# Start of the kernel: the load of x in two pieces, and the mean of squares of the first norm from pair sums

A Trainium2 kernel in raw Bass, reviewed for correctness before it was run.

## The reference

~~~python
import jax, jax.numpy as jnp
from jax import lax
import numpy as np
D_MODEL = 1024
BATCH = 1
SEQ = 256
DEPTH = 2
GRID_W = 64
CTX_LEN = 256
N_MIXERS = 3
MOD_CHUNKS = 6
NORM_EPS = 1e-6
SGU_CHUNK = 128
SGU_WIDTH = 2 * D_MODEL
SGU_GROUPS = 8
SGU_GROUP_DIM = SGU_WIDTH // SGU_GROUPS
POOL_WINDOWS = (2, 4, 8, 16)
POOL_WIDTH = D_MODEL
POOL_GROUPS = len(POOL_WINDOWS)
POOL_GROUP_DIM = POOL_WIDTH // POOL_GROUPS
HEAD_DIM = 128
N_Q_HEADS = D_MODEL // HEAD_DIM
N_KV_HEADS = 2
Q_PER_KV = N_Q_HEADS // N_KV_HEADS
AXIS_DIM = HEAD_DIM // 2
ROPE_THETA = 10000.0
ATTN_BLOCK = 128
PEER_HEADS = 8
PEER_KEYS = 128
PEER_EXPERTS = PEER_KEYS * PEER_KEYS
PEER_TOPK = 16
PEER_QDIM = 256
PEER_HALF = PEER_QDIM // 2
PEER_CHUNK = 128
kernel_name = 'hybrid_diffusion_sgu_pool_gqa_peer'
def _rmsnorm(x, gain):
    xf = x.astype(jnp.float32)
    y = xf * lax.rsqrt(jnp.mean(xf * xf, axis=-1, keepdims=True) + NORM_EPS)
    return (y * gain.astype(jnp.float32)).astype(x.dtype)
def _modulate(x, gain, shift, scale):
    return _rmsnorm(x, gain) * (1 + scale) + shift
def _gelu(x):
    return jax.nn.gelu(x, approximate=False)
def _sgu_mixer(h, w_in, v_gain, w_s, b_s, w_out):
    bsz, length, _ = h.shape
    z = _gelu(h @ w_in)
    u, v = z[..., :SGU_WIDTH], z[..., SGU_WIDTH:]
    v = _rmsnorm(v, v_gain).reshape(bsz, length // SGU_CHUNK, SGU_CHUNK, SGU_GROUPS, SGU_GROUP_DIM)
    sv = jnp.einsum('gpq,bnqgd->bnpgd', w_s, v) + b_s.T[:, :, None]
    return (u * sv.reshape(bsz, length, SGU_WIDTH)) @ w_out
def _pool_mixer(h, w_in, w_grp, scale, w_out):
    bsz, length, _ = h.shape
    z = (h @ w_in).astype(jnp.float32).reshape(bsz, length, POOL_GROUPS, POOL_GROUP_DIM)
    cs = jnp.concatenate([jnp.zeros_like(z[:, :1]), jnp.cumsum(z, axis=1)], axis=1)
    t = jnp.arange(length)[:, None]
    half = jnp.array(POOL_WINDOWS, dtype=jnp.int32)[None, :] // 2
    lo = jnp.clip(t - half, 0, length)
    hi = jnp.clip(t + half, 0, length)
    gidx = jnp.arange(POOL_GROUPS)[None, :]
    cnt = (hi - lo).astype(jnp.float32)[None, :, :, None]
    pooled = (cs[:, hi, gidx] - cs[:, lo, gidx]) / cnt - z
    y = jnp.einsum('blgc,gcd->blgd', pooled, w_grp.astype(jnp.float32)).reshape(bsz, length, POOL_WIDTH)
    y = (y * scale.astype(jnp.float32)).astype(h.dtype)
    return y @ w_out
def _axial_rope_tables(length):
    rows = length // GRID_W
    r, col = jnp.meshgrid(jnp.arange(rows), jnp.arange(GRID_W), indexing='ij')
    pos = jnp.stack([r.reshape(-1), col.reshape(-1)], axis=-1).astype(jnp.float32)
    freqs = ROPE_THETA ** (-jnp.arange(0, AXIS_DIM, 2, dtype=jnp.float32) / AXIS_DIM)
    ang = pos[:, :, None] * freqs
    return jnp.cos(ang), jnp.sin(ang)
def _apply_axial_rope(x, cos, sin):
    xf = x.astype(jnp.float32).reshape(*x.shape[:-1], 2, AXIS_DIM)
    x1, x2 = xf[..., :AXIS_DIM // 2], xf[..., AXIS_DIM // 2:]
    c = cos[None, :, None]
    s = sin[None, :, None]
    out = jnp.concatenate([x1 * c - x2 * s, x2 * c + x1 * s], axis=-1)
    return out.reshape(x.shape).astype(x.dtype)
def _attend(q, k, v):
    s = jnp.einsum('bqhgd,bkhd->bhgqk', q, k).astype(jnp.float32) * (HEAD_DIM ** -0.5)
    p = jax.nn.softmax(s, axis=-1).astype(v.dtype)
    return jnp.einsum('bhgqk,bkhd->bqhgd', p, v)
def _attn_mixer(h_lat, h_ctx, w_qkv, q_gain, k_gain, w_o, need_ctx):
    def project(h):
        b, l, _ = h.shape
        qkv = h @ w_qkv
        nq, nk = N_Q_HEADS * HEAD_DIM, N_KV_HEADS * HEAD_DIM
        q = _rmsnorm(qkv[..., :nq].reshape(b, l, N_Q_HEADS, HEAD_DIM), q_gain)
        k = _rmsnorm(qkv[..., nq:nq + nk].reshape(b, l, N_KV_HEADS, HEAD_DIM), k_gain)
        v = qkv[..., nq + nk:].reshape(b, l, N_KV_HEADS, HEAD_DIM)
        return q, k, v
    bsz, length, _ = h_lat.shape
    ctx_len = h_ctx.shape[1]
    q_lat, k_lat, v_lat = project(h_lat)
    q_ctx, k_ctx, v_ctx = project(h_ctx)
    cos, sin = _axial_rope_tables(length)
    q_lat = _apply_axial_rope(q_lat, cos, sin).reshape(bsz, length, N_KV_HEADS, Q_PER_KV, HEAD_DIM)
    k_lat = _apply_axial_rope(k_lat, cos, sin)
    keys = jnp.concatenate([k_lat, k_ctx], axis=1)
    vals = jnp.concatenate([v_lat, v_ctx], axis=1)
    qb = q_lat.reshape(bsz, length // ATTN_BLOCK, ATTN_BLOCK, N_KV_HEADS, Q_PER_KV, HEAD_DIM).swapaxes(0, 1)
    o = lax.map(lambda blk: _attend(blk, keys, vals), qb)
    y_lat = o.swapaxes(0, 1).reshape(bsz, length, N_Q_HEADS * HEAD_DIM) @ w_o
    y_ctx = None
    if need_ctx:
        qc = q_ctx.reshape(bsz, ctx_len, N_KV_HEADS, Q_PER_KV, HEAD_DIM)
        y_ctx = _attend(qc, k_ctx, v_ctx).reshape(bsz, ctx_len, N_Q_HEADS * HEAD_DIM) @ w_o
    return y_lat, y_ctx
def _peer(h, w_q, k1, k2, u_tab, v_tab):
    n_tok = h.shape[0]
    q = (h @ w_q).reshape(n_tok, PEER_HEADS, PEER_QDIM)
    s1 = jnp.einsum('thd,hnd->thn', q[..., :PEER_HALF], k1).astype(jnp.float32)
    s2 = jnp.einsum('thd,hnd->thn', q[..., PEER_HALF:], k2).astype(jnp.float32)
    v1, i1 = lax.top_k(s1, PEER_TOPK)
    v2, i2 = lax.top_k(s2, PEER_TOPK)
    cand = (v1[..., :, None] + v2[..., None, :]).reshape(n_tok, PEER_HEADS, PEER_TOPK * PEER_TOPK)
    cidx = (i1[..., :, None] * PEER_KEYS + i2[..., None, :]).reshape(n_tok, PEER_HEADS, PEER_TOPK * PEER_TOPK)
    best, pos = lax.top_k(cand, PEER_TOPK)
    eidx = jnp.take_along_axis(cidx, pos, axis=-1)
    gate = jax.nn.softmax(best, axis=-1).astype(h.dtype)
    def block(args):
        hc, ic, gc = args
        act = jnp.einsum('chkd,cd->chk', jnp.take(u_tab, ic, axis=0), hc)
        return jnp.einsum('chk,chkd->cd', _gelu(act) * gc, jnp.take(v_tab, ic, axis=0))
    nb = n_tok // PEER_CHUNK
    out = lax.map(block, (h.reshape(nb, PEER_CHUNK, -1),
                          eidx.reshape(nb, PEER_CHUNK, PEER_HEADS, PEER_TOPK),
                          gate.reshape(nb, PEER_CHUNK, PEER_HEADS, PEER_TOPK)))
    return out.reshape(n_tok, -1)
def setup_inputs(seed: int = 0) -> dict:
    key = jax.random.key(seed)
    ks = iter(jax.random.split(key, 32))
    def nrm(shape, scale):
        return jax.random.normal(next(ks), shape, jnp.float32) * scale
    d = D_MODEL
    n_sgu = len(range(0, DEPTH, N_MIXERS))
    n_pool = len(range(1, DEPTH, N_MIXERS))
    n_attn = len(range(2, DEPTH, N_MIXERS))
    qkv_w = (N_Q_HEADS + 2 * N_KV_HEADS) * HEAD_DIM
    return {
        'x': nrm((BATCH, SEQ, d), 1.0),
        'c': nrm((BATCH, d), 1.0),
        'ctx': nrm((BATCH, CTX_LEN, d), 1.0),
        'c_ctx': nrm((d,), 1.0),
        'ada_w': nrm((DEPTH, d, MOD_CHUNKS * d), 0.5 * d ** -0.5),
        'ada_b': nrm((DEPTH, MOD_CHUNKS * d), 0.02),
        'norm1_g': 1.0 + nrm((DEPTH, d), 0.05),
        'norm2_g': 1.0 + nrm((DEPTH, d), 0.05),
        'sgu_w_in': nrm((n_sgu, d, 2 * SGU_WIDTH), d ** -0.5),
        'sgu_v_gain': 1.0 + nrm((n_sgu, SGU_WIDTH), 0.05),
        'sgu_w_s': nrm((n_sgu, SGU_GROUPS, SGU_CHUNK, SGU_CHUNK), SGU_CHUNK ** -0.5),
        'sgu_b_s': 1.0 + nrm((n_sgu, SGU_GROUPS, SGU_CHUNK), 0.05),
        'sgu_w_out': nrm((n_sgu, SGU_WIDTH, d), SGU_WIDTH ** -0.5),
        'pool_w_in': nrm((n_pool, d, POOL_WIDTH), d ** -0.5),
        'pool_w_grp': nrm((n_pool, POOL_GROUPS, POOL_GROUP_DIM, POOL_GROUP_DIM), POOL_GROUP_DIM ** -0.5),
        'pool_scale': 1.0 + nrm((n_pool, POOL_WIDTH), 0.05),
        'pool_w_out': nrm((n_pool, POOL_WIDTH, d), POOL_WIDTH ** -0.5),
        'attn_w_qkv': nrm((n_attn, d, qkv_w), d ** -0.5),
        'attn_q_gain': 1.0 + nrm((n_attn, HEAD_DIM), 0.05),
        'attn_k_gain': 1.0 + nrm((n_attn, HEAD_DIM), 0.05),
        'attn_w_o': nrm((n_attn, N_Q_HEADS * HEAD_DIM, d), (N_Q_HEADS * HEAD_DIM) ** -0.5),
        'peer_w_q': nrm((DEPTH, d, PEER_HEADS * PEER_QDIM), d ** -0.5),
        'peer_k1': nrm((DEPTH, PEER_HEADS, PEER_KEYS, PEER_HALF), PEER_HALF ** -0.5),
        'peer_k2': nrm((DEPTH, PEER_HEADS, PEER_KEYS, PEER_HALF), PEER_HALF ** -0.5),
        'peer_u': nrm((DEPTH, PEER_EXPERTS, d), d ** -0.5),
        'peer_v': nrm((DEPTH, PEER_EXPERTS, d), PEER_HEADS ** -0.5),
        'final_gain': 1.0 + nrm((d,), 0.05),
    }
def reference(x, c, ctx, c_ctx, ada_w, ada_b, norm1_g, norm2_g, sgu_w_in, sgu_v_gain, sgu_w_s, sgu_b_s,
              sgu_w_out, pool_w_in, pool_w_grp, pool_scale, pool_w_out, attn_w_qkv, attn_q_gain, attn_k_gain,
              attn_w_o, peer_w_q, peer_k1, peer_k2, peer_u, peer_v, final_gain):
    bsz, seq, d = x.shape
    ctx_len = ctx.shape[1]
    x_lat, x_ctx = x, ctx
    for i in range(DEPTH):
        kind, j = i % N_MIXERS, i // N_MIXERS
        need_ctx = i < DEPTH - 1
        mod_lat = jnp.split((jax.nn.silu(c) @ ada_w[i] + ada_b[i])[:, None, :], MOD_CHUNKS, axis=-1)
        mod_ctx = jnp.split((jax.nn.silu(c_ctx) @ ada_w[i] + ada_b[i])[None, None, :], MOD_CHUNKS, axis=-1)
        h_lat = _modulate(x_lat, norm1_g[i], mod_lat[0], mod_lat[1])
        h_ctx = _modulate(x_ctx, norm1_g[i], mod_ctx[0], mod_ctx[1]) if (need_ctx or kind == 2) else None
        y_ctx = None
        if kind == 0:
            y_lat = _sgu_mixer(h_lat, sgu_w_in[j], sgu_v_gain[j], sgu_w_s[j], sgu_b_s[j], sgu_w_out[j])
            if need_ctx:
                y_ctx = _sgu_mixer(h_ctx, sgu_w_in[j], sgu_v_gain[j], sgu_w_s[j], sgu_b_s[j], sgu_w_out[j])
        elif kind == 1:
            y_lat = _pool_mixer(h_lat, pool_w_in[j], pool_w_grp[j], pool_scale[j], pool_w_out[j])
            if need_ctx:
                y_ctx = _pool_mixer(h_ctx, pool_w_in[j], pool_w_grp[j], pool_scale[j], pool_w_out[j])
        else:
            y_lat, y_ctx = _attn_mixer(h_lat, h_ctx, attn_w_qkv[j], attn_q_gain[j], attn_k_gain[j],
                                       attn_w_o[j], need_ctx)
        x_lat = x_lat + mod_lat[2] * y_lat
        if need_ctx:
            x_ctx = x_ctx + mod_ctx[2] * y_ctx
        f_lat_in = _modulate(x_lat, norm2_g[i], mod_lat[3], mod_lat[4]).reshape(bsz * seq, d)
        if need_ctx:
            f_ctx_in = _modulate(x_ctx, norm2_g[i], mod_ctx[3], mod_ctx[4]).reshape(bsz * ctx_len, d)
            f = _peer(jnp.concatenate([f_lat_in, f_ctx_in], axis=0), peer_w_q[i], peer_k1[i], peer_k2[i],
                      peer_u[i], peer_v[i])
            f_lat = f[:bsz * seq]
            x_ctx = x_ctx + mod_ctx[5] * f[bsz * seq:].reshape(bsz, ctx_len, d)
        else:
            f_lat = _peer(f_lat_in, peer_w_q[i], peer_k1[i], peer_k2[i], peer_u[i], peer_v[i])
        x_lat = x_lat + mod_lat[5] * f_lat.reshape(bsz, seq, d)
    return _rmsnorm(x_lat, final_gain)
_drawn_inputs = setup_inputs
def setup_inputs(seed=0):
    import zlib
    import numpy as np
    out = dict(_drawn_inputs(seed))
    spreads = {}
    factors = {'norm2_g': 2.966, 'sgu_v_gain': 4.01, 'sgu_b_s': 4.168, 'pool_scale': 4.04}
    for name, (base, spread) in spreads.items():
        noise = np.random.default_rng([zlib.crc32(name.encode()), seed]).standard_normal(out[name].shape)
        drawn = base * np.exp(spread * noise) if base else spread * noise
        out[name] = __import__('jax').numpy.asarray(drawn.astype(out[name].dtype))
    for name, factor in factors.items():
        out[name] = (out[name] * factor).astype(out[name].dtype)
    return out
~~~

## The kernel before

This version passed the check below.

Parts that the change does not touch are left out, as marked.

~~~python
from contextlib import ExitStack
import concourse.bass as bass
import numpy as np
from concourse import mybir
P = 128
D = 1024
KT = D // P
T = 256
TT = T // P
LAYERS = 2
CHUNKS = 6
EPS = 1e-6
SGU_W = 2048
SGU_FT = SGU_W // P
SGU_G = 8
HEADS = 8
KEYS = 128
TOPK = 16
HK = HEADS * TOPK
PG = 4
PAD = 8
EXP_TILES = KEYS
RAW = 4
BANKS = 4
HALF = 512
BAND = KEYS // 2
GRP = 8
NGRP = T // GRP
PAIRS = NGRP // 2
POOL_ORDER = [4, 5, 6, 7, 2, 3, 0, 1]
STREAM = [("w_v", 0, 16), ("w_u", 0, 16), ("w_out", 0, 16), ("w_q", 0, 16), ("u", 0, EXP_TILES), ("v", 0, EXP_TILES),
          ("p_in", 1, 8), ("p_out", 1, 8), ("w_q", 1, 16), ("u", 1, EXP_TILES), ("v", 1, EXP_TILES)]
BASE = {}
TOTAL = 0
# ... lines 35 to 37 left out
def build(nc, xt_d, c_d, ada_d, adab_d, n1_d, n2_d, fg_d, w_in_d, vg_d, ws_d, bs_d, w_out_d, p_in_d, p_grp_d,
# ... lines 39 to 41 left out
    ALU, ACT, AX = mybir.AluOpType, mybir.ActivationFunctionType, mybir.AxisListType
# ... lines 43 to 50 left out
    with ctx:
        def sb(name, shape, dt=fp32, at=None):
            return (at or ctx).enter_context(nc.sbuf_tensor(name, shape, dt))
        def sem(name):
            return ctx.enter_context(nc.semaphore(name))
        XT = sb("XT", [P, KT, T])
# ... lines 57 to 91 left out
        eps = sb("eps", [P, 1])
        mean_w = sb("mean_w", [P, P])
        ident = sb("ident", [P, P])
        tick = sb("tick", [P, 8])
# ... lines 96 to 102 left out
        with ExitStack() as mix:
            UV = sb("UV", [P, 32, T], at=mix)
            gH = sb("gH", [P, SGU_FT, T], f32r, at=mix)
            gL = sb("gL", [P, SGU_FT, T], f32r, at=mix)
            vtok = sb("vtok", [P, TT, SGU_W], at=mix)
            sq = sb("sq", [P, KT, T], at=mix)
            hf = sb("hf", [P, KT, T], at=mix)
            bs = sb("bs", [P, SGU_G, P], at=mix)
            ws = sb("ws", [P, SGU_G, P], at=mix)
            keys = sb("keys", [P, 2, HEADS, KEYS], at=mix)
            Z = sb("Z", [P, KT, PAD + T + PAD], at=mix)
# ... lines 114 to 132 left out
        with ExitStack() as tk:
            sb("under_topk", [P, 80 * T], at=tk)
            S = sb("S", [P, TT, 2 * HEADS, KEYS], at=tk)
# ... lines 136 to 139 left out
            C = sb("C", [P, HEADS, TOPK * TOPK], at=tk)
            M = sb("M", [P, HK // 2, TOPK], bf16, at=tk)
# ... lines 142 to 146 left out
        with ExitStack() as rr:
            R = sb("R", [P, EXP_TILES, T], at=rr)
# ... lines 149 to 151 left out
        ring = [ctx.enter_context(nc.psum_tensor(f"ring{b}", [P, 512], fp32)) for b in range(BANKS)]
        O = [ctx.enter_context(nc.psum_tensor(f"O{b}", [P, 512], fp32)) for b in range(2)]
        O23 = ctx.enter_context(nc.psum_tensor("O23", [P, D], fp32))
        O += [O23[:, 0:HALF], O23[:, HALF:]]
        s_first = sem("s_first")
        s_bias = sem("s_bias")
        s_x = sem("s_x")
        s_keys = sem("s_keys")
        s_small = sem("s_small")
        s_const = sem("s_const")
        s_silu = sem("s_silu")
        s_ada = [sem(f"s_ada{x}") for x in range(4)]
        s_gates = [sem(f"s_gates{x}") for x in range(6)]
        s_front = [sem(f"s_front{x}") for x in range(16)]
        s_half = sem("s_half")
        s_hl = sem("s_hl")
        s_sum = sem("s_sum")
        s_query = sem("s_query")
        s_query_sum = sem("s_query_sum")
        s_acc = sem("s_acc")
        s_row = sem("s_row")
        s_cond = sem("s_cond")
        s_filled = sem("s_filled")
        s_shift = sem("s_shift")
        s_raw = [sem(f"s_raw{x}") for x in range(RAW)]
        s_h = sem("s_h")
        s_l0 = sem("s_l0")
        s_l1 = sem("s_l1")
        s_low = sem("s_low")
        s_low_p = sem("s_low_p")
        s_pe = sem("s_pe")
        s_bank_a = sem("s_bank_a")
        s_bank_v = sem("s_bank_v")
        s_res = sem("s_res")
        s_sq = sem("s_sq")
        s_ms = sem("s_ms")
        s_tot = sem("s_tot")
        s_std = sem("s_std")
        s_inv = sem("s_inv")
        s_rstd = sem("s_rstd")
        s_first_l = sem("s_first_l")
        s_unit = sem("s_unit")
        s_fraw = [sem(f"s_fraw{x}") for x in range(9)]
        s_gain = sem("s_gain")
        s_rooted = sem("s_rooted")
        s_xn = sem("s_xn")
        s_hf = sem("s_hf")
        s_hH = sem("s_hH")
        s_hin = sem("s_hin")
        s_vc = sem("s_vc")
        s_ssq = sem("s_ssq")
        s_vstd = sem("s_vstd")
        s_vn = sem("s_vn")
        s_mixed = sem("s_mixed")
        s_sv = sem("s_sv")
        s_gf = sem("s_gf")
        s_gH = sem("s_gH")
        s_gL = sem("s_gL")
        s_sc = sem("s_sc")
        s_scc = sem("s_scc")
        s_diff = sem("s_diff")
        s_exp = sem("s_exp")
        s_sel = sem("s_sel")
        s_selT = sem("s_selT")
        s_eq = sem("s_eq")
# ... lines 217 to 238 left out
        def modcol(layer, chunk, j=0, n=KT):
            at = (layer * CHUNKS + chunk) * KT + j
            return mod[:, at:at + n]
        wsn = sq[:, :, :].rearrange("p a b -> p (a b)").rearrange("p (c n) -> p c n", c=TT)
        MIX_AT = {3: (0, 1), 4: (2, 3), 5: (4, 5), 6: (6, 7), 8: (8, 9), 11: (10, 11), 13: (12, 13), 14: (14, 15)}
        HIGH_AT = {8: (0, 1), 9: (2, 3), 10: (4, 5), 11: (6, 7), 12: (8,), 13: (9, 10), 14: (11,), 15: (12, 13)}
        LOW_AT = {9: (0, 1), 10: (2, 3), 11: (4, 5), 12: (6, 7), 13: (8,), 14: (9, 10), 15: (11,)}
# ... lines 246 to 248 left out
        BIAS, SMALL = 16 * len(bias_loads), 16 * len(small_loads)
        NORMS = 2 * LAYERS + 1
        ADA_FRONT, ADA_U0, ADA_V0, ADA_U1 = 2 * KT, 5 * KT, 6 * KT, 11 * KT
        ADA_U = (ADA_U0, ADA_U1)
        U_LOADS = (0, 2, 3, 4, 5, 6, 8, 9, 10, 11, 12, 13)
        U_ADA = (0, 1, 2, 4, 5, 6, 7, 8)
        OUT_LOADS = (6, 7, 9, 10, 11, 12)
        def gate_slot(m):
            return (m - ADA_FRONT + 2) % 6
        ADA_END = 12 * KT
        ADA_SLOTS = tuple(s for s in range(12) if s % 3 < 2)
        OUT_ADA = (1, 1, 1, 1, 1, 1, 0, 0, 1, 1, 0, 1, 1, 2, 0, 0)
        BLOCK_GROUPS = 3
        FRONT_RAW = range(3, 12)
# ... lines 263 to 265 left out
        BLOCK_TILES = 4 * BLOCK_GROUPS
        V_LO, V_HI = BAND, 124
        W_V, W_U, W_OUT = BASE["w_v", 0], BASE["w_u", 0], BASE["w_out", 0]
        ACT_EVACS = 32
        QUERY_NARROW, QUERY_WIDE = 3, 13
        ACT_PER_LAYER = QUERY_NARROW + EXP_TILES
        SEARCH = BAND
        NARROW = 4
        WIDE_TILES = EXP_TILES - NARROW
        STEP_US = [1.71 + 1.32 * (n == 10) for n in range(23)]
        STEP_US += [2.38 + 1.5 * (n % 4 == 0) for n in range(16)] + [2.34, 2.34, 0.6, 2.9, 2.6] + [1.81, 2.5, 1.22] * 8 + [2.8]
        SUM_US, TILE_US, FIRST_SUM_US = 0.42, 2.84, 13.0
        SUMS_AFTER = {}
# ... lines 279 to 284 left out
        SUMS_REST = range(tile, BAND)
        GATE_UNIT = 2.0 ** 14
        HALVES = (0, BASE["p_in", 1] - BASE["u", 0])
        BY_POOL = (BASE["u", 0], BASE["u", 1] - SEARCH)
        WHOLE = (BASE["u", 0] + SEARCH, BASE["u", 1] + SEARCH - (BASE["p_in", 1] - BASE["u", 0] - SEARCH))
        @block.sync
        def _(sp):
            def load(src, base, i, s, first=False):
                if not first:
                    sp.wait_ge(s_pe, 4 * i + (base + s - 3))
                tile = src[s] if first else src[ds(4 * i + s, 1)]
                sp.dma_start(raw[s % RAW][:, :], tile).then_inc(s_raw[s % RAW], 16)
            def load_early(m):
                if m >= ADA_FRONT + 4:
                    sp.wait_ge(s_acc, m - 6 + 1)
                sp.dma_start(ada_m[gate_slot(m)][:, :], ada_d[m]).then_inc(s_gates[gate_slot(m)], 16)
            def load_ada(place, m):
                sp.wait_ge(s_acc, m - len(place) + 1)
                sp.dma_start(place[m % len(place)][:, :], ada_d[m]).then_inc(s_ada[m % 4], 16)
            def load_front(n):
                sp.dma_start(ada_f[n][:, :], ada_d[n // 2 + (KT, 0)[n % 2]]).then_inc(s_front[n], 16)
            def load_gate(t):
                if t in FRONT_RAW:
                    if t == FRONT_RAW[-1]:
                        sp.wait_ge(s_acc, 1)
                    sp.dma_start(front_raw[t - 3][:, :], stream_dram["w_v", 0][t]).then_inc(s_fraw[t - 3], 16)
                else:
                    if t >= RAW:
                        sp.wait_ge(s_pe, t - RAW + 1)
                    sp.dma_start(raw[t % RAW][:, :], stream_dram["w_v", 0][t]).then_inc(s_raw[t % RAW], 16)
            def load_ada_v(x, k):
                sp.wait_ge(s_acc, KT * x + (ADA_V0 + k - 3))
                sp.dma_start(ada_v[k % 4][:, :], ada_d[ds(KT * x + (ADA_V0 + k), 1)]).then_inc(s_ada[k % 4], 16)
            sp.dma_start(csT[:, :], c_d).then_inc(s_first, 16)
            sp.dma_start(XT[:, :, :], xt_d).then_inc(s_x, 16)
            for g in range(4):
                if g == 0:
                    load_gate(0)
                load_front(4 * g)
                load_front(4 * g + 1)
                load_gate(3 * g + (g == 0))
                load_front(4 * g + 2)
                load_front(4 * g + 3)
                if g:
                    load_gate(3 * g + 1)
                load_gate(3 * g + 2)
            for dst, src in small_loads:
                sp.dma_start(dst, src).then_inc(s_small, 16)
            m = ADA_FRONT
            for t in range(BLOCK_TILES, 16):
                if t == BLOCK_TILES:
                    load_early(m)
                    m += 1
                if t < BLOCK_TILES + 3:
                    load_early(m)
                    m += 1
                load_gate(t)
            for t in range(2):
                load_early(m)
                m += 1
            for t in range(16):
                load(stream_dram["w_u", 0], W_U, t // 4, t % 4)
# ... lines 347 to 401 left out
        def _(pool):
            pool.memset(ident[:, :], 0.0).then_inc(s_const, 1)
            pool.memset(mean_w[:, :], 1.0 / D).then_inc(s_const, 1)
            pool.memset(eps[:, :], EPS).then_inc(s_const, 1)
            pool.iota(iota[:, :], [[1, KEYS]], base=0, channel_multiplier=0,
# ... lines 407 to 464 left out
        def _(act):
# ... lines 466 to 470 left out
            def square(j):
                return nc.scalar.activation(sq[:, j, :], XT[:, j, :], ACT.Square).then_inc(s_sq, 1)
            def root(n):
                for tt in range(TT):
                    act.wait_ge(s_ms, TT * n + tt + 1)
                    nc.scalar.activation(std[:, tt:tt + 1], O[tt][:, 0:1], ACT.Sqrt, bias=eps[:, :]).then_inc(s_std, 1)
            def high_h(n, k):
                act.wait_ge(s_xn, KT * n + k + 1)
                nc.scalar.activation(hH[:, k, :], sq[:, k, :], ACT.Identity,
                                     bias=modcol(n // 2, 3 * (n % 2), k, 1)).then_inc(s_hH, 1)
            def norm(n):
                root(n)
                if n % 2:
                    split_high(BASE["w_q", n // 2], 0, 2)
                if n < NORMS - 1:
                    for k in range(KT):
                        high_h(n, k)
            def gated_high(f, count):
                act.wait_ge(s_gf, count)
                nc.scalar.activation(gH[:, f, :], UV[:, SGU_FT + f, :], ACT.Copy).then_inc(s_gH, 1)
            def warm():
                nc.scalar.activation(tick[:, 6:7], eps[:, :], ACT.Gelu)
            def warm_root():
                nc.scalar.activation(tick[:, 6:7], eps[:, :], ACT.Sqrt)
            for dst, src in bias_loads:
                act.dma_start(dst, src).then_inc(s_bias, 16)
            act.wait_ge(s_first, 16)
            nc.scalar.activation(csT[:, :], csT[:, :], ACT.Silu).then_inc(s_silu, 1)
            act.wait_ge(s_const, 5)
            warm_root()
            act.wait_ge(s_x, 16)
            for j in range(KT):
                square(j)
            split_high(W_V, 0, 0)
            root(0)
            def front_h(k):
                act.wait_ge(s_acc, 2 * k + 1)
                nc.scalar.activation(gs[:, 0, k:k + 1], modcol(0, 1, k, 1), ACT.Identity, scale=n1[:, k:k + 1],
                                     bias=adab[:, KT + k:KT + k + 1]).then_inc(s_gain, 1)
                act.wait_ge(s_rooted, k + 1)
                act.wait_ge(s_gain, 2 * k + 1)
                nc.scalar.activation(sq[:, k, :], sq[:, k, :], ACT.Copy, scale=gs[:, 0, k:k + 1]).then_inc(s_xn, 1)
                act.wait_ge(s_acc, 2 * k + 2)
                nc.scalar.activation(modcol(0, 0, k, 1), modcol(0, 0, k, 1), ACT.Identity,
                                     bias=adab[:, k:k + 1]).then_inc(s_gain, 1)
                act.wait_ge(s_gain, 2 * k + 2)
                high_h(0, k)
            def front_high(t):
                if t in FRONT_RAW:
                    act.wait_ge(s_fraw[t - 3], 16)
                    if t >= RAW:
                        act.wait_ge(s_pe, t - RAW + 1)
                    nc.scalar.activation(wH[t % RAW][:, :], front_raw[t - 3][:, :], ACT.Copy).then_inc(s_h, 1)
                else:
                    split_high(W_V, 0, t)
            act.wait_ge(s_unit, 1)
            for g in range(4):
                front_h(2 * g)
                front_high(3 * g + 1)
                front_h(2 * g + 1)
# ... lines 531 to 537 left out
            for layer in range(LAYERS):
                if layer == 0:
# ... lines 540 to 544 left out
                    def tokens_squared(g):
                        for c in range(TT):
                            act.wait_ge(s_bank_a, 4 + 4 * g + 2 * c + 2)
                            nc.scalar.activation((sq, hf)[c][:, 2 * g:2 * g + 2, :].rearrange("p a b -> p (a b)"),
                                                 vtok[:, c, g * HALF:g * HALF + HALF], ACT.Square,
                                                 accum_out=ssq[:, 4 * c + g:4 * c + g + 1]).then_inc(s_vc, 1)
# ... lines 551 to 762 left out
        def _(dve):
# ... lines 764 to 803 left out
            def modulations(lo_chunk, hi_chunk, norms, unit=None):
                lo, hi = lo_chunk * KT, hi_chunk * KT
                dve.wait_ge(s_acc, hi)
                last = step(nc.vector.tensor_tensor(mod[:, lo:hi], mod[:, lo:hi], adab[:, lo:hi], ALU.add))
                after(last)
                if unit is not None:
                    last = step(nc.vector.tensor_scalar(mod[:, lo:hi], mod[:, lo:hi], unit, None, ALU.mult))
                for m in norms:
                    gain = (n1, n2)[m % 2]
                    last = step(nc.vector.scalar_tensor_tensor(gs[:, m, :], modcol(m // 2, 3 * (m % 2) + 1), 1.0,
                                                               gain[:, m // 2 * KT:m // 2 * KT + KT], ALU.add, ALU.mult))
                after(last)
            def inverse_root(n):
                dve.wait_ge(s_std, TT * (n + 1))
                nc.vector.reciprocal(inv[:, :], std[:, :]).then_inc(s_inv, 1)
            def scaled(n, k):
                nc.vector.scalar_tensor_tensor(sq[:, k, :], XT[:, k, :], gs[:, n, k:k + 1], O[2][:, 0:T], ALU.mult,
                                               ALU.mult).then_inc(s_xn, 1)
            def low_h(n, k):
                dve.wait_ge(s_hH, KT * n + k + 1)
                nc.vector.scalar_tensor_tensor(hL[:, k, :], sq[:, k, :], modcol(n // 2, 3 * (n % 2), k, 1),
                                               hH[:, k, :].bitcast(fp32), ALU.add, ALU.subtract).then_inc(s_hin, 1)
            def norm(n):
                inverse_root(n)
                dve.wait_ge(s_rstd, n + 1)
                if n == NORMS - 1:
                    for k in range(KT):
                        ins = nc.vector.scalar_tensor_tensor(hf[:, k, :], XT[:, k, :], fg[:, k:k + 1], O[2][:, 0:T], ALU.mult,
                                                             ALU.mult)
                        if k % 2:
# ... lines 834 to 845 left out
            def add_square(n, j):
                total = O[1][:, T:2 * T]
                if j < 2:
                    return
                dve.wait_ge(s_sq, KT * n + j)
                if j == 2:
                    after(step(nc.vector.tensor_tensor(total, sq[:, 0, :], sq[:, 1, :], ALU.add)))
                elif j < KT - 1:
                    after(step(nc.vector.tensor_tensor(total, total, sq[:, j - 1, :], ALU.add)))
                else:
                    nc.vector.tensor_tensor(sq[:, KT - 2, :], total, sq[:, KT - 2, :], ALU.add).then_inc(s_tot, 1)
            def residual(layer, chunk, j, bank, half=0):
                return nc.vector.scalar_tensor_tensor(XT[:, j, :], bank[:, half * T:half * T + T],
                                                      modcol(layer, chunk, j, 1), XT[:, j, :], ALU.mult, ALU.add)
            dve.wait_ge(s_const, 5)
            nc.vector.tensor_copy(iota_b[:, :], iota[:, :])
            def window(x):
                return vtok[:, 1, x * T:x * T + T]
            def window_ready(g):
                def ends(row):
                    return row.rearrange("p (b e) -> p b e", e=PAD)[:, 0:T // PAD:T // PAD - 1, :]
                place, hi_t, lo_t = window(0), ends(window(1)), ends(window(2))
                if g == PG - 1:
                    step(nc.vector.tensor_scalar(place[:, 0:P], iota_b[:, :], 0.0, None, ALU.add))
                    after(step(nc.vector.tensor_scalar(place[:, P:T], iota_b[:, :], float(P), None, ALU.add)))
                half = float(1 << g)
                after(steps[0])
                step(nc.vector.memset(window(3 + g), 0.5 / half))
                step(nc.vector.tensor_scalar(hi_t, ends(place), half, float(T), ALU.add, ALU.min))
                after(step(nc.vector.tensor_scalar(lo_t, ends(place), -half, 0.0, ALU.add, ALU.max)))
                after(step(nc.vector.tensor_tensor(hi_t, hi_t, lo_t, ALU.subtract)))
                step(nc.vector.reciprocal(ends(window(3 + g)), hi_t))
            nc.vector.memset(tick[:, 1:2], 0.0).then_inc(s_bank_v, 4)
            nc.vector.memset(tick[:, 2:3], 0.0).then_inc(s_bank_a, 4)
            dve.wait_ge(s_bias, BIAS)
            nc.vector.scalar_tensor_tensor(adab[:, KT:2 * KT], adab[:, KT:2 * KT], 1.0, n1[:, 0:KT], ALU.add, ALU.mult)\
                .then_inc(s_unit, 1)
            dve.wait_ge(s_row, 2)
            def rooted(k):
                nc.vector.tensor_tensor(sq[:, k, :], XT[:, k, :], O[1][:, 0:T], ALU.mult).then_inc(s_rooted, 1)
            ada_front(0)
            ada_front(1)
            inverse_root(0)
            dve.wait_ge(s_x, 16)
            dve.wait_ge(s_rstd, 1)
            rooted(0)
            rooted(1)
            ada_front(2)
            low_h(0, 0)
            ada_front(3)
            for k in (2, 3, 4):
                rooted(k)
            low_h(0, 1)
            ada_front(4)
            for k in (5, 6, 7):
                rooted(k)
            ada_front(5)
            for k in range(3, KT):
                low_h(0, k - 1)
                ada_front(2 * k)
                ada_front(2 * k + 1)
            low_h(0, KT - 1)
            dve.wait_ge(s_cond, 2)
            m = ADA_FRONT
            for t in range(BLOCK_TILES, 16):
                front_low(t)
                ada_early(m)
                m += 1
            low_first(W_U, 0, 0)
            low_first(W_U, 0, 1)
            for layer in range(LAYERS):
                if layer == 0:
                    def gate_tile(f):
                        dve.wait_ge(s_mixed, f + 1)
                        g = f // (SGU_FT // SGU_G)
                        nc.vector.scalar_tensor_tensor(
                            hf[:, f % 8, :].rearrange("p (c t) -> p c t", c=TT),
                            O[f % 4][:, 0:T].rearrange("p (c t) -> p c t", c=TT), vg[:, f:f + 1],
                            bs[:, g:g + 1, :].to_broadcast([P, TT, P]), ALU.mult, ALU.add).then_inc(s_sv, 1)
                    def gate_by(f):
                        dve.wait_ge(s_sv, f + 1)
# ... lines 927 to 933 left out
                    for t in range(16):
# ... lines 935 to 939 left out
                        if t == 0:
                            dve.wait_ge(s_vc, 8)
                            nc.vector.tensor_reduce(ssum[:, :], ssq[:, :].rearrange("p (c f) -> p c f", c=TT), AX.X,
                                                    ALU.add).then_inc(s_ssq, 1)
                        if t == 1:
                            dve.wait_ge(s_small, SMALL)
# ... lines 946 to 980 left out
                else:
                    base = BASE["p_in", 1]
                    W = PAD + T + PAD
# ... lines 984 to 992 left out
                    def pool(j):
# ... lines 994 to 996 left out
                        after(step(nc.vector.tensor_tensor(lev[0][:, :, 1:W - 1], z2[:, :, 0:W - 2], z2[:, :, 1:W - 1],
                                                           ALU.add)))
                        lo, hi, cur = 1, W - 1, 0
                        for m in range(1, g + 1):
                            r = 1 << (m - 1)
                            lo, hi = lo + r, hi - r
                            after(step(nc.vector.tensor_tensor(lev[1 - cur][:, :, lo:hi], lev[cur][:, :, lo - r:hi - r],
                                                               lev[cur][:, :, lo + r:hi + r], ALU.add)))
                            cur = 1 - cur
                        pooled = vtok[:, 0, 2 * g * T:(2 * g + 2) * T].rearrange("p (c t) -> p c t", c=2)
# ... lines 1007 to 1062 left out
                def query_sum(t):
                    dve.wait_ge(s_query, QUERY_WIDE * layer + t - QUERY_NARROW + 1)
                    nc.vector.tensor_tensor(UV[:, t, :], ring[t % 4][:, 0:T], UV[:, t, :], ALU.add).then_inc(s_query_sum, 1)
                for t in range(16):
                    if t == 2:
# ... lines 1068 to 1185 left out
                def search_sum(t):
                    dve.wait_ge(s_hl, wide_before(layer, t + 1))
                    nc.vector.tensor_tensor(R[:, t, :], ring[t % 4][:, 0:T], R[:, t, :], ALU.add).then_inc(s_sum, 1)
                for n in range(69):
                    topk_step(n)
# ... lines 1191 to 1214 left out
                def whole_sum(i, s):
                    dve.wait_ge(s_hl, 4 * i + wide_before(layer, BAND + s + 1))
                    row = R[:, ds(4 * i + (BAND + s), 1), :].rearrange("p a t -> p (a t)")
                    nc.vector.tensor_tensor(row, ring[s % 4][:, 0:T], row, ALU.add).then_inc(s_sum, 1)
                for s in range(4):
                    ahead_whole(base + BAND, 0, s)
# ... lines 1221 to 1300 left out
        def _(pe):
            mm = nc.tensor.matmul
            def tile_product(base, i, s, bank, xH, xL, k0=0, first=True, last=True, pairs=None, whole=None, by_pool=None):
                if whole is not None:
# ... lines 1305 to 1307 left out
                for k in range(KT):
# ... lines 1309 to 1314 left out
                    a, b = wH[s % RAW][:, k * P:k * P + P], wL[s % RAW][:, k * P:k * P + P]
                    mm(bank[:, 0:T], a, xH[:, k0 + k, :], start=(first and k == 0), stop=False)
                    mm(bank[:, 0:T], a, xL[:, k0 + k, :], start=False, stop=False)
                    ins = mm(bank[:, 0:T], b, xH[:, k0 + k, :], start=False, stop=(last and k == KT - 1))
                ins.then_inc(s_pe, 1)
            def first_tiles(base, n, emptied, before, count):
                def high(t, k):
                    mm(ring[t][:, 0:T], wH[t][:, k * P:k * P + P], hH[:, k, :], start=(k == 0), stop=False)
                    mm(ring[t][:, 0:T], wL[t][:, k * P:k * P + P], hH[:, k, :], start=False, stop=False)
                def low(t, k):
                    ins = mm(ring[t][:, 0:T], wH[t][:, k * P:k * P + P], hL[:, k, :], start=False, stop=(k == KT - 1))
                    if k == KT - 1:
                        ins.then_inc(s_pe, 1)
# ... lines 1328 to 1350 left out
            def gate_block(g, s, kk):
# ... lines 1352 to 1361 left out
                for tt in range(TT):
                    a = hH[:, k, tt * P:tt * P + P]
                    mm(gate_bank(g, tt)[:, :], a, high, start=(k == 0), stop=False)
                    mm(gate_bank(g, tt)[:, :], a, low, start=False, stop=False)
                if g == 0:
                    pe.wait_ge(s_hin, k + 1)
                for tt in range(TT):
                    ins = mm(gate_bank(g, tt)[:, :], hL[:, k, tt * P:tt * P + P], high, start=False, stop=(k == KT - 1))
                if kk:
                    ins.then_inc(s_pe, 1)
            def stage(name, layer, emptied, before, lo=0, hi=None, **made):
                base = BASE[name, layer]
                tiles = {n: t for n, l, t in STREAM}[name]
                with pe.Fori(lo // 4, (tiles if hi is None else hi) // 4) as i:
                    for s in range(4):
                        pe.wait_ge(emptied, 4 * i + (before + s + 1))
                        tile_product(base, i, s, ring[s], hH, hL, **made)
            def mean(n, j):
                first = KT - 2 if n % 2 else 0
                if n % 2 and j == first:
                    pe.wait_ge(s_tot, n // 2 + 1)
                else:
                    pe.wait_ge(s_sq, KT * n + j + 1)
                for tt in range(TT):
                    ins = mm(O[tt][:, 0:P], sq[:, j, tt * P:tt * P + P], mean_w[:, :], start=(j == first), stop=(j == KT - 1))
                    if j == KT - 1:
                        ins.then_inc(s_ms, 1)
            def spread(n, bank=None):
                pe.wait_ge(s_inv, n + 1)
                for tt in range(TT):
                    ins = mm((O[2] if bank is None else bank)[:, tt * P:tt * P + P], inv[:, tt:tt + 1].to_broadcast([P, P]), ident[:, :],
                             start=True, stop=True)
                ins.then_inc(s_rstd, 1)
            def keep_clock(n, bank=None):
                for _ in range(n):
                    mm((ring[3] if bank is None else bank)[:, 0:P], mean_w[:, :], ident[:, :], start=True, stop=True)
            def mix_tile(f):
                if f == 0:
# ... lines 1400 to 1402 left out
                for c in range(TT):
                    ins = mm(O[f % 4][:, c * P:c * P + P], vtok[:, c, f * P:f * P + P],
                             wsn[:, c, f // (SGU_FT // SGU_G) * P:f // (SGU_FT // SGU_G) * P + P], start=True, stop=True)
                ins.then_inc(s_mixed, 1)
            def group_product(n):
# ... lines 1408 to 1414 left out
                for kk in range(2):
                    at, k = (2 * f + kk) * P, f // 2 * 2 + kk
                    ins = mm(pool_bank(n)[:, 0:T], wg[:, at:at + P], vtok[:, 0, k * T:k * T + T],
                             start=(kk == 0), stop=(kk == 1))
                ins.then_inc(s_pg, 1)
            def scores(layer, j):
                if layer == 0 and j == 0:
                    pe.wait_ge(s_keys, 32)
                if j < QUERY_NARROW:
                    pe.wait_ge(s_bank_a, 4 + ACT_EVACS + ACT_PER_LAYER * layer + j + 1)
                else:
                    pe.wait_ge(s_query_sum, QUERY_WIDE * layer + j - QUERY_NARROW + 1)
                b = j // 4
                if b > 1 and j % 4 == 0:
                    pe.wait_ge(s_scc, 8 * layer + 2 * (b - 1))
                for tt in range(TT):
                    ins = mm(score_bank(b, tt)[:, j % 4 * P:j % 4 * P + P], UV[:, j, tt * P:tt * P + P],
                             keys[:, j % 2, j // 2, :], start=True, stop=True)
                    if j % 4 == 3:
                        ins.then_inc(s_sc, 1)
            pe.wait_ge(s_const, 5)
            pe.wait_ge(s_silu, 1)
            for k in range(KT):
                ins = mm(O[2 + k // 4][:, k % 4 * P:k % 4 * P + P], csT[:, k:k + 1].to_broadcast([P, P]), ident[:, :],
                         start=True, stop=True)
                if k % 4 == 3:
                    ins.then_inc(s_row, 1)
            keep_clock(6)
            for j in range(KT):
                mean(0, j)
            keep_clock(6)
            spread(0, O[1])
            keep_clock(8, ring[2])
            for layer in range(LAYERS):
                if layer == 0:
                    for s in range(4):
                        gate_block(0, s, 0)
                        if s == 0:
                            gate_block(1, s, 0)
                        gate_block(0, s, 1)
                        if s:
                            gate_block(1, s, 0)
                        gate_block(1, s, 1)
                        if s == 0:
                            pe.wait_ge(s_rooted, KT)
                        gate_block(2, s, 0)
                        gate_block(2, s, 1)
                    pe.wait_ge(s_acc, ADA_FRONT)
                    pe.wait_ge(s_cond, 2)
                    for s in range(4):
                        gate_block(3, s, 0)
                        gate_block(3, s, 1)
                    for t in range(16):
                        pe.wait_ge(s_bank_a, (6, 8, 10, 12)[t] if t < 4 else 16 + t + 1)
                        tile_product(W_U, t // 4, t % 4, ring[t % 4], hH, hL)
                        for f in MIX_AT.get(t, ()):
                            mix_tile(f)
# ... lines 1472 to 1482 left out
                else:
# ... lines 1484 to 1486 left out
                    def out_blocks(j, lo, hi):
                        for k in range(lo, hi):
# ... lines 1489 to 1492 left out
                            a, b = wH[j % RAW][:, k * P:k * P + P], wL[j % RAW][:, k * P:k * P + P]
                            mm(ring[j % 4][:, 0:T], a, gH[:, k, :], start=(k == 0), stop=False)
                            mm(ring[j % 4][:, 0:T], a, gL[:, k, :], start=False, stop=False)
                            ins = mm(ring[j % 4][:, 0:T], b, gH[:, k, :], start=False, stop=(k == KT - 1))
                        if hi == KT:
                            ins.then_inc(s_pe, 1)
# ... lines 1499 to 1523 left out
                if layer == 0:
                    pe.wait_ge(s_acc, ADA_U0)
                keep_clock(4, O[3])
                mean(n, KT - 2)
                mean(n, KT - 1)
                keep_clock(4, O[3])
                spread(n)
                keep_clock(5)
                before = ACT_EVACS + ACT_PER_LAYER * layer + QUERY_NARROW
                def bank_free(t):
# ... lines 1534 to 1537 left out
                def query_product(i, s):
                    base, bank = BASE["w_q", layer], ring[s]
                    pe.wait_ge(s_l0, base - HALVES[layer] + 4 * i + s + 1)
                    for k in range(KT):
                        mm(bank[:, :], wH[s][:, k * P:k * P + P], hX[:, k, :, :].rearrange("p two t -> p (two t)"),
                           start=(k == 0), stop=False)
                    for k in range(KT):
                        if k == 4:
                            pe.wait_ge(s_l1, base - HALVES[layer] + 4 * i + s + 1)
                        ins = mm(bank[:, 0:T], wL[s][:, k * P:k * P + P], hH[:, k, :], start=False, stop=(k == KT - 1))
                    ins.then_inc(s_pe, 1)
                first_tiles(BASE["w_q", layer], n, s_bank_a, before - QUERY_NARROW, QUERY_NARROW)
# ... lines 1550 to 1557 left out
                def grids(i, x, band):
                    pe.wait_ge(s_one, 2 * i + ((2 * layer + band) * NGRP + x + 1))
                    for t in range(GRP):
                        grid = (O, ring)[band][x][:, t * BAND:(t + 1) * BAND]
                        for part in range(2):
                            ins = mm(grid, oneB[x][:, t, :], oneA[x][:, t, part, :], start=(part == 0), stop=(part == 1))
                    ins.then_inc(s_grid, 1)
                def wide_product(base, i, s, bank, lows, made):
                    pe.wait_ge(lows, 4 * i + (base - made + s + 1))
                    for k in range(KT):
                        mm(bank[:, :], wH[s][:, k * P:k * P + P], hX[:, k, :, :].rearrange("p two t -> p (two t)"),
                           start=(k == 0), stop=False)
                    for k in range(KT):
                        ins = mm(bank[:, 0:T], wL[s][:, k * P:k * P + P], hH[:, k, :], start=False, stop=(k == KT - 1))
                    ins.then_inc(s_pe, 1)
                def search_tiles(lo, hi, first=False):
# ... lines 1574 to 1605 left out
                def values(i, s, first=False, last=False):
                    pe.wait_ge(s_gL2, 4 * i + (layer * EXP_TILES + s + 1))
                    pe.wait_ge(s_low, 4 * i + (base - WHOLE[layer] + s + 1))
                    for half in range(2):
                        high = wH[s][:, half * HALF:half * HALF + HALF]
                        low = wL[s][:, half * HALF:half * HALF + HALF]
                        for tt in range(TT):
                            o = O[2 * tt + half]
                            a = gateH[s][:, tt * P:tt * P + P]
                            b = gateL[s][:, tt * P:tt * P + P]
                            mm(o[:, :], a, high, start=first, stop=False)
                            mm(o[:, :], a, low, start=False, stop=False)
                            ins = mm(o[:, :], b, high, start=False, stop=last)
                        if last and half == 0:
                            ins.then_inc(s_half, 1)
# ... lines 1621 to 1662 left out
def kernel(**inputs):
# ... lines 1664 to 1698 left out
    args = [nc.dram_tensor(f"in_{k}", v.shape, mybir.dt.from_np(v.dtype), kind="ExternalInput").ap()
            for k, v in arrays.items()]
    out = nc.dram_tensor("out_t", (P, KT, T), mybir.dt.float32, kind="ExternalOutput").ap()
# ... lines 1702 to 1705 left out
~~~

## The change

The change shortens the path to the first RMS norm. The input `XT` arrives as two half loads, so that ScalarE can square the first four tiles while the second half is still moving. VectorE adds neighbouring squared tiles, which leaves TensorE four pairs of reduction matmuls in place of eight. The reciprocal of the root moves ahead of the second `ada_front`, so that the broadcast of the norm factor can start sooner.

~~~diff
--- before.py
+++ after.py
@@ -185,8 +185,9 @@
         s_res = sem("s_res")
         s_sq = sem("s_sq")
         s_ms = sem("s_ms")
         s_tot = sem("s_tot")
+        s_pair = sem("s_pair")
         s_std = sem("s_std")
         s_inv = sem("s_inv")
         s_rstd = sem("s_rstd")
         s_first_l = sem("s_first_l")
@@ -315,9 +316,10 @@
             def load_ada_v(x, k):
                 sp.wait_ge(s_acc, KT * x + (ADA_V0 + k - 3))
                 sp.dma_start(ada_v[k % 4][:, :], ada_d[ds(KT * x + (ADA_V0 + k), 1)]).then_inc(s_ada[k % 4], 16)
             sp.dma_start(csT[:, :], c_d).then_inc(s_first, 16)
-            sp.dma_start(XT[:, :, :], xt_d).then_inc(s_x, 16)
+            for x in range(2):
+                sp.dma_start(XT[:, 4 * x:4 * x + 4, :], xt_d[:, 4 * x:4 * x + 4, :]).then_inc(s_x, 16)
             for g in range(4):
                 if g == 0:
                     load_gate(0)
                 load_front(4 * g)
@@ -497,10 +499,11 @@
             act.wait_ge(s_first, 16)
             nc.scalar.activation(csT[:, :], csT[:, :], ACT.Silu).then_inc(s_silu, 1)
             act.wait_ge(s_const, 5)
             warm_root()
-            act.wait_ge(s_x, 16)
             for j in range(KT):
+                if j % 4 == 0:
+                    act.wait_ge(s_x, 4 * j + 16)
                 square(j)
             split_high(W_V, 0, 0)
             root(0)
             def front_h(k):
@@ -879,15 +882,18 @@
             nc.vector.memset(tick[:, 2:3], 0.0).then_inc(s_bank_a, 4)
             dve.wait_ge(s_bias, BIAS)
             nc.vector.scalar_tensor_tensor(adab[:, KT:2 * KT], adab[:, KT:2 * KT], 1.0, n1[:, 0:KT], ALU.add, ALU.mult)\
                 .then_inc(s_unit, 1)
+            for j in range(0, KT, 2):
+                dve.wait_ge(s_sq, j + 2)
+                nc.vector.tensor_tensor(sq[:, j, :], sq[:, j, :], sq[:, j + 1, :], ALU.add).then_inc(s_pair, 1)
             dve.wait_ge(s_row, 2)
             def rooted(k):
                 nc.vector.tensor_tensor(sq[:, k, :], XT[:, k, :], O[1][:, 0:T], ALU.mult).then_inc(s_rooted, 1)
             ada_front(0)
+            inverse_root(0)
             ada_front(1)
-            inverse_root(0)
-            dve.wait_ge(s_x, 16)
+            dve.wait_ge(s_x, 32)
             dve.wait_ge(s_rstd, 1)
             rooted(0)
             rooted(1)
             ada_front(2)
@@ -1438,11 +1444,14 @@
                 ins = mm(O[2 + k // 4][:, k % 4 * P:k % 4 * P + P], csT[:, k:k + 1].to_broadcast([P, P]), ident[:, :],
                          start=True, stop=True)
                 if k % 4 == 3:
                     ins.then_inc(s_row, 1)
-            keep_clock(6)
-            for j in range(KT):
-                mean(0, j)
+            for j in range(0, KT, 2):
+                pe.wait_ge(s_pair, j // 2 + 1)
+                for tt in range(TT):
+                    ins = mm(O[tt][:, 0:P], sq[:, j, tt * P:tt * P + P], mean_w[:, :], start=(j == 0), stop=(j == KT - 2))
+                    if j == KT - 2:
+                        ins.then_inc(s_ms, 1)
             keep_clock(6)
             spread(0, O[1])
             keep_clock(8, ring[2])
             for layer in range(LAYERS):
~~~

## The check

The check is the build for the chip, then a run in the instruction-level simulator with its race detector on. The run must end, and the outputs must be finite and agree with the reference within bounds. The ways it can end:

A. it passes
B. a data race: two accesses to the same memory (SBUF, PSUM or DRAM) that nothing orders, a PSUM bank conflict among them
C. a semaphore race: a wait that different increments can meet, or an increment or clear that is not ordered with a wait and can change what the wait sees
D. deadlock or hang: instructions wait on each other for ever, whether the build finds the cycle, the simulator stops, or the run times out
E. NaN or inf turns up in an output or on the way
F. wrong values: finite, but they differ from the reference by more than the check allows
G. a read of memory that was never written or still holds another tile's data, or an access out of bounds
H. the build refuses the kernel: no space, an operand or instruction that the hardware rules do not allow, or a check of the builder such as low-precision accumulation
I. the chip stops the program with an error

## The review, before the run

**`s_x`, the split load (least trust).** The sync queue now issues two loads back to back: `sp.dma_start(XT[:, 4 * x:4 * x + 4, :], ...).then_inc(s_x, 16)` for x = 0 and 1. No wait stands between them, and both raise the same semaphore to a total of 32.

ScalarE waits `act.wait_ge(s_x, 4 * j + 16)` at j = 0 and j = 4, that is for 16 and then 32. The wait for 32 needs both loads whole and is sound. The wait for 16 is meant to say "the first half has landed", but nothing ties it to the first load.

A DMA's 16 is made of single increments from up to 16 engines that finish independently. The Trainium skill page "DMA: Bandwidth & Descriptors" says that two DMAs in flight on one semaphore can fill each other's count, and that completion on an issuing queue is not FIFO. For example, 10 increments of load 0 and 6 of load 1 give 16, while part of `XT[:, 0:4, :]` is still unwritten. `square(0)` would then read it.

Before the change there was one load and one threshold, so the count was unambiguous.

The rest of the kernel avoids this pattern. `s_front` has 16 semaphores for 16 loads and `s_fraw` has nine for nine loads. `s_bias` and `s_small` are shared, but the waits shown ask for the full totals `BIAS` and `SMALL`. The ring loads on `s_raw` wait on `s_pe` before a slot's semaphore is used again. No such gate covers the second half of x. A race detector should reject the wait for 16.

**`sq` and `s_pair`.** ScalarE writes tile j and raises `s_sq`. VectorE waits `s_sq >= j + 2` for j = 0, 2, 4, 6, so it waits for 2, 4, 6 and 8 against eight increments. It adds in place with identical input and output patterns, which is safe. TensorE waits `s_pair` 1 to 4 against four increments. Later norms still find `s_sq` at KT per norm, and `s_tot` is untouched.

**Reuse of `sq`.** `rooted(k)` overwrites all eight tiles only after `s_rstd >= 1`. That follows the chain mean matmuls, `s_ms`, `root(0)`, `s_std`, `inverse_root(0)`, `s_inv`, `spread`. The mean waited for all four pair sums, so VectorE's reads of the odd tiles and TensorE's reads of the even tiles are both closed.

**Deadlock.** VectorE now waits for the squares before `s_row`. The squares need only `s_first`, `s_const` and `s_x`. TensorE raises `s_row` before it waits on `s_pair`. `root(0)` needs `s_ms`, which needs only the pair sums. `inverse_root(0)` comes before `ada_front(1)`, and nothing shown on the way to `s_std` needs that second accumulation. `s_unit` is raised before the pair loop. No cycle is visible.

**PSUM.** The mean writes `O[0]` and `O[1]`. Start falls on j = 0 and stop on j = 6, which is `KT - 2`, and `s_ms` still gets two increments. `spread(0, O[1])` overwrites that bank only after `s_inv`, hence after ScalarE read it. The removed `keep_clock(6)` only wrote scratch data to `ring[3]`.

**Other reads of `XT`.** VectorE waits `s_x >= 32` before `rooted`, so every later use on VectorE is covered.

**Shapes and numerics.** `xt_d[:, 4x:4x+4, :]` matches its target. The sum of two fp32 squares before the mean only changes rounding. One more semaphore should fit.

The remaining doubt is whether the tool treats two loads on one queue as ordered, or reports the fault as a data race on `XT` instead.

A 0.15, B 0.08, C 0.71, D 0.02, E 0.01, F 0.01, G 0.01, H 0.01, I 0.00

Forecast: C

## The result

The version failed with a semaphore race.

~~~text
SemaphoreRace: Activation (I-1360) waits for semaphore $102 s_x >= 16, which can be met by SP (I-53) (incremented it to 16) and also by SP (I-54) (incremented it to 32): on hardware the wait may pass after either.
~~~

## The repair

A later version passed the same check. Against the failing version:

~~~diff
--- before.py
+++ after.py
@@ -181,18 +181,19 @@
         s_low_p = sem("s_low_p")
         s_pe = sem("s_pe")
         s_bank_a = sem("s_bank_a")
         s_bank_v = sem("s_bank_v")
         s_res = sem("s_res")
         s_sq = sem("s_sq")
         s_ms = sem("s_ms")
         s_tot = sem("s_tot")
         s_pair = sem("s_pair")
+        s_x_rest = sem("s_x_rest")
         s_std = sem("s_std")
         s_inv = sem("s_inv")
         s_rstd = sem("s_rstd")
         s_first_l = sem("s_first_l")
         s_unit = sem("s_unit")
         s_fraw = [sem(f"s_fraw{x}") for x in range(9)]
         s_gain = sem("s_gain")
         s_rooted = sem("s_rooted")
         s_xn = sem("s_xn")
@@ -312,19 +313,19 @@
                 else:
                     if t >= RAW:
                         sp.wait_ge(s_pe, t - RAW + 1)
                     sp.dma_start(raw[t % RAW][:, :], stream_dram["w_v", 0][t]).then_inc(s_raw[t % RAW], 16)
             def load_ada_v(x, k):
                 sp.wait_ge(s_acc, KT * x + (ADA_V0 + k - 3))
                 sp.dma_start(ada_v[k % 4][:, :], ada_d[ds(KT * x + (ADA_V0 + k), 1)]).then_inc(s_ada[k % 4], 16)
             sp.dma_start(csT[:, :], c_d).then_inc(s_first, 16)
             for x in range(2):
-                sp.dma_start(XT[:, 4 * x:4 * x + 4, :], xt_d[:, 4 * x:4 * x + 4, :]).then_inc(s_x, 16)
+                sp.dma_start(XT[:, 4 * x:4 * x + 4, :], xt_d[:, 4 * x:4 * x + 4, :]).then_inc((s_x, s_x_rest)[x], 16)
             for g in range(4):
                 if g == 0:
                     load_gate(0)
                 load_front(4 * g)
                 load_front(4 * g + 1)
                 load_gate(3 * g + (g == 0))
                 load_front(4 * g + 2)
                 load_front(4 * g + 3)
                 if g:
@@ -496,19 +497,19 @@
                 nc.scalar.activation(tick[:, 6:7], eps[:, :], ACT.Sqrt)
             for dst, src in bias_loads:
                 act.dma_start(dst, src).then_inc(s_bias, 16)
             act.wait_ge(s_first, 16)
             nc.scalar.activation(csT[:, :], csT[:, :], ACT.Silu).then_inc(s_silu, 1)
             act.wait_ge(s_const, 5)
             warm_root()
             for j in range(KT):
                 if j % 4 == 0:
-                    act.wait_ge(s_x, 4 * j + 16)
+                    act.wait_ge((s_x, s_x_rest)[j // 4], 16)
                 square(j)
             split_high(W_V, 0, 0)
             root(0)
             def front_h(k):
                 act.wait_ge(s_acc, 2 * k + 1)
                 nc.scalar.activation(gs[:, 0, k:k + 1], modcol(0, 1, k, 1), ACT.Identity, scale=n1[:, k:k + 1],
                                      bias=adab[:, KT + k:KT + k + 1]).then_inc(s_gain, 1)
                 act.wait_ge(s_rooted, k + 1)
                 act.wait_ge(s_gain, 2 * k + 1)
@@ -886,19 +887,20 @@
             for j in range(0, KT, 2):
                 dve.wait_ge(s_sq, j + 2)
                 nc.vector.tensor_tensor(sq[:, j, :], sq[:, j, :], sq[:, j + 1, :], ALU.add).then_inc(s_pair, 1)
             dve.wait_ge(s_row, 2)
             def rooted(k):
                 nc.vector.tensor_tensor(sq[:, k, :], XT[:, k, :], O[1][:, 0:T], ALU.mult).then_inc(s_rooted, 1)
             ada_front(0)
             inverse_root(0)
             ada_front(1)
-            dve.wait_ge(s_x, 32)
+            dve.wait_ge(s_x, 16)
+            dve.wait_ge(s_x_rest, 16)
             dve.wait_ge(s_rstd, 1)
             rooted(0)
             rooted(1)
             ada_front(2)
             low_h(0, 0)
             ada_front(3)
             for k in (2, 3, 4):
                 rooted(k)
             low_h(0, 1)
~~~

## Which parts matter

Each of these was run through the same check:

- only the part of the repair at lines 190 to 190 (from `s_std = sem("s_std")`) of the failing version: failed with a semaphore race, as before
- the repair without its part at lines 321 to 321 (from `sp.dma_start(XT[:, 4 * x:4 * x + 4, :], xt_d[:, 4 * x:4 * x + 4, :]).t`) of the failing version: failed with a semaphore race, as before
- the repair without its part at lines 505 to 505 (from `act.wait_ge(s_x, 4 * j + 16)`) of the failing version: deadlocked ("DeadlockException: Deadlock detected! / simulate(): machine quiescent with 61 timeline(s) still parked — deadlock: /   core 0 I-1145: parked on SemWait { wait: SyncWait { sync_type: semaphore, id: 147, ant_name: Some("s_h"), wait_mode: sem_ge_imm, wait_value: Some(1), wait_reg: None }, receive_overhead_ns: 35 }")
- the repair without its part at lines 895 to 895 (from `dve.wait_ge(s_x, 32)`) of the failing version: deadlocked ("DeadlockException: Deadlock detected! / simulate(): machine quiescent with 17 timeline(s) still parked — deadlock: /   core 0 I-1148: parked on SemWait { wait: SyncWait { sync_type: semaphore, id: 147, ant_name: Some("s_h"), wait_mode: sem_ge_imm, wait_value: Some(2), wait_reg: None }, receive_overhead_ns: 35 }")

## Why

The fault lies in the two loads of `XT` and the first ScalarE wait on them. The sync queue issues both halves with nothing between them, and both raise one semaphore: `sp.dma_start(XT[:, 4 * x:4 * x + 4, :], xt_d[:, 4 * x:4 * x + 4, :]).then_inc(s_x, 16)`. In program order the trip x = 0 takes `s_x` from 0 to 16 and the trip x = 1 takes it from 16 to 32. These match the message's SP (I-53) "incremented it to 16" and SP (I-54) "incremented it to 32".

ScalarE waits with `act.wait_ge(s_x, 4 * j + 16)`. At j = 0 this is 16, and at j = 4 it is 32. The other wait shown, on VectorE, asks for 32. So the message's wait for 16 is the one at j = 0, which guards `square(0)` to `square(3)`.

Those squares need the first load, but the condition only asks for 16 units of increment. If some of the second load's single increments fill the count before all of the first load's are in, the wait passes while the first half of `XT` is not known to be there. Nothing delays the second load until the wait for 16 has passed, so the checker reports that either increment can meet it. The two waits for 32 need both loads whole and are not ambiguous. The version before had one load and waits for 16, with one increment to meet them.

The repair gives each load its own semaphore: `.then_inc((s_x, s_x_rest)[x], 16)`. ScalarE then waits for 16 on the one that belongs to the half it is about to square, and VectorE waits for 16 on both. Each wait now has exactly one load that can meet it. This is a cure and not a silencing, because the wait at j = 0 names the very load whose data is read, and the overlap of squaring with the second load is kept.

The runs of parts show that the pieces belong together.

- The declaration of `s_x_rest` alone leaves the race, since nothing uses it.
- Without the changed load line, both loads still raise `s_x`, and the wait for 16 is ambiguous as before.
- Without the changed ScalarE wait, `s_x` ends at 16. ScalarE passes j = 0 to 3 and stands for ever at `s_x >= 32` for j = 4. Further down in its own order comes `split_high(W_V, 0, 0)`. Its body is left out, but the parked wait on `s_h` for 1 fits that call being the first to raise `s_h`.
- Without the changed VectorE wait, VectorE stands at `dve.wait_ge(s_x, 32)`, which in its order comes before `rooted(0)`. ScalarE gets past `split_high(W_V, 0, 0)` and enters `front_h(0)`, where `act.wait_ge(s_rooted, k + 1)` asks for 1. That increment would come from `rooted(0)`, so ScalarE waits for VectorE and never reaches `front_high(1)`. The parked wait on `s_h` for 2 fits this.

The two changed waits are therefore needed because the new load line stops `s_x` at 16. They are not separate faults of the failing version.

The pair sums, `s_pair`, the shortened mean on TensorE and the earlier `inverse_root(0)` stand unchanged in the version that passed, so they have nothing to do with the failure. Keeping one semaphore and waiting for 32 at j = 0 should also remove the ambiguity, but it gives up the overlap; not run.

The evidence does not settle whether the two loads ever complete in an order that hurts. No run above shows a wrong value from it.

## On a chip

Yes, it can do harm on a chip: the Trainium skill page "DMA: Bandwidth & Descriptors" says that up to 16 engines finish one DMA independently, and that on trn2 two DMAs in flight on one semaphore were seen to let a wait pass while some partitions were still stale. Here ScalarE could square part of `XT[:, 0:4, :]` before it has landed and spoil the mean of squares of the first norm. That rests on the page and the code; no run on a chip is shown, and how often it would strike is unknown.

## The review in hindsight

The review forecast C and named the line and the wait that the tool then reported. The deciding step was to ask what the value 16 proves once two loads with no wait between them raise the same semaphore: "nothing ties it to the first load."

It separated that wait from the wait for 32, which needs both loads whole, and the message indeed complains only about 16. It also set the new code beside `s_front` and `s_fraw`, which have one semaphore per load, and beside `s_bias` and `s_small`, whose waits shown ask for the full total. The repair follows the first of these patterns.

Its clearing of `sq`, `s_pair`, the PSUM banks and the moved `inverse_root(0)` is borne out, since all of that is unchanged in the version that passed. The doubt it kept, that the tool might treat two loads on one queue as ordered, is answered by the message. No real flaw shows in the argument.

## What to carry to other kernels

When one load is split into several so that compute can start on the first piece, give each piece its own semaphore, or wait only for the full total. The Trainium skill asks for one semaphore per in-flight slot, because a partial count does not say whose bytes have landed, even when one queue issued both. When the increments are moved to a new semaphore, change every wait on the old total on every engine: each of the two waits left at 32 here ended in a deadlock.
